# A change to a kernel

A Trainium2 kernel in raw Bass. Each change is traced through the code before it is run; then its result is given, and at the end why.

## The inputs

From the reference program:

~~~python
D_MODEL = 2048
BATCH = 1
SEQ = 512
DEPTH = 1
CHUNK = 64
N_PREV_CHUNKS = 8
BAND = (N_PREV_CHUNKS + 1) * CHUNK
ATTN_HEADS = 8
ATTN_HEAD_DIM = 128
ATTN_WIDTH = ATTN_HEADS * ATTN_HEAD_DIM
REL_CLIP = 128
SSM_WIDTH = D_MODEL // 2
SSM_GROUP = 16
SSM_GROUPS = SSM_WIDTH // SSM_GROUP
SSM_STATE = 64
DT_MIN = 0.001
DT_MAX = 0.1
IN_SPLITS = (ATTN_WIDTH, 2 * ATTN_WIDTH, 3 * ATTN_WIDTH, 3 * ATTN_WIDTH + SSM_WIDTH,
             3 * ATTN_WIDTH + SSM_WIDTH + D_MODEL)
IN_WIDTH = 3 * ATTN_WIDTH + SSM_WIDTH + 2 * D_MODEL
PEER_HEADS = 8
PEER_NKEYS = 128
PEER_EXPERTS = PEER_NKEYS * PEER_NKEYS
PEER_HALF = 128
PEER_QDIM = 2 * PEER_HALF
PEER_TOPK = 16
PEER_BLOCK = 128
PLE_DIM = 256
LN_EPS = 1e-5
kernel_name = "hybrid_chunk_attn_s5_peer_deepnorm"
~~~

The reference program's inputs, by name, type and shape:

~~~text
x: float32 [1, 512, 2048]
p: float32 [1, 1, 512, 256]
ln_in_g: float32 [2048]
ln_in_b: float32 [2048]
w_in: float32 [1, 2048, 8192]
attn_rel_bias: float32 [1, 8, 257]
ssm_lam_re: float32 [1, 64, 64]
ssm_lam_im: float32 [1, 64, 64]
ssm_log_dt: float32 [1, 64]
ssm_b_re: float32 [1, 64, 64, 16]
ssm_b_im: float32 [1, 64, 64, 16]
ssm_c_re: float32 [1, 64, 16, 64]
ssm_c_im: float32 [1, 64, 16, 64]
ssm_d: float32 [1, 64, 16]
w_ssm_glu: float32 [1, 1024, 1024]
w_attn_up: float32 [1, 1024, 2048]
w_ssm_up: float32 [1, 1024, 2048]
w_mix_out: float32 [1, 2048, 2048]
ln1_g: float32 [1, 2048]
ln1_b: float32 [1, 2048]
w_peer_q: float32 [1, 2048, 2048]
peer_sub_keys: float32 [1, 8, 2, 128, 128]
peer_u: float32 [1, 16384, 2048]
peer_v: float32 [1, 16384, 2048]
ple_w_in: float32 [1, 256, 2048]
ple_norm_g: float32 [1, 2048]
ple_w_gate: float32 [1, 2048, 2048]
ln2_g: float32 [1, 2048]
ln2_b: float32 [1, 2048]
~~~

## The kernel

This version passes the check below. Parts that the changes do not touch are left out, as marked.

~~~python
import concourse.bass as bass
import numpy as np
from concourse import mybir
F32 = mybir.dt.float32
F32R = mybir.dt.float32r
U32 = mybir.dt.uint32
ALU = mybir.AluOpType
ACT = mybir.ActivationFunctionType
AX = mybir.AxisListType
P = 128
S = 512
D = 2048
# ... lines 13 to 17 left out
GROUPS, GCH, ST = 64, 16, 64
# ... lines 19 to 25 left out
SB = EB // 4
GATES_AT = 2
U_PLAIN, U_LATE = 16, 12
V_RAWS = 3
TD = TT - 1
SD = TD * P
SB_EARLY = HEADS
PAIRS = SB // 2
T_PART, C_PART = TD - 1, 2
# ... lines 35 to 41 stand in the diff
V_TILES = tuple(T_PART if c == C_PART else TD for c, k in V_SLABS)
V_AT = tuple(sum(V_TILES[:m]) for m in range(9))
# ... lines 44 to 50 stand in the diff
PLE_TURNS = (7, 11, 13, 14)
ROWS = 4
PLE = 256
GLU_ORDER = (0, 4, 5, 1, 6, 7, 2, 3)
LN2_ORDER = (TD,) + tuple(range(TD))
POOL_TILES = ((), (), ())
EPS = 1e-5
ALPHA = 2.0 ** 0.25
SCALE = DH ** -0.5
SL = 2048
HALF = SL // 2
# ... lines 62 to 80 left out
BLK_V = BLK_U + U_PLAIN + U_LATE
FAST = (N_U - U_PLAIN - U_LATE) // 2
# ... lines 83 to 87 left out
RAW_V = RAW_LATE + U_LATE // 2
# ... lines 89 to 100 left out
def cmul(eng, o_re, o_im, a, b, ta, tb, minus_im=False):
# ... lines 102 to 104 left out
    eng.tensor_tensor(o_re, ta, tb, ALU.subtract)
# ... lines 106 to 109 left out
    if minus_im:
        last = eng.scalar_tensor_tensor(o_im, ta, -1.0, tb, ALU.mult, ALU.subtract)
    else:
        last = eng.tensor_tensor(o_im, ta, tb, ALU.add)
    eng.drain()
    return last
def build_trunk(nc, x, p_t, vecs, weights, band_ext, lam_re, lam_im, log_dt, b_in, c_in, d_skip,
                keys_t, ple_w, out):
    kb = 1024
    base = 1152
    ring_at, a_at = base, base + 48 * kb
    c_at = a_at + 64 * kb
    k_at = c_at + 32 * kb
    w_at = k_at + 2 * kb
    def sb(name, shape, at, dt=F32):
        return nc.alloc_sbuf_tensor_at(name, shape, dt, offset=int(at))
    def w(name, shape, at_kb, dt=F32):
        return sb(name, shape, w_at + at_kb * kb, dt)
    raw = [sb(f"raw{i}", [P, SL], ring_at + 8 * kb * i) for i in range(2)]
    whi = [sb(f"whi{i}", [P, SL], ring_at + 16 * kb + 8 * kb * i, F32R) for i in range(2)]
    wlo = [sb(f"wlo{i}", [P, SL], ring_at + 32 * kb + 8 * kb * i, F32R) for i in range(2)]
    h0_hi = sb("h0_hi", [P, DC, S], a_at, F32R)
    h0_lo = sb("h0_lo", [P, DC, S], a_at + 32 * kb, F32R)
# ... lines 133 to 186 left out
    ya_hi = sb("ya_hi", [P, WC, S], a_at, F32R)
    ya_lo = sb("ya_lo", [P, WC, S], a_at + 16 * kb, F32R)
    y2_hi = sb("y2_hi", [P, WC, S], a_at + 32 * kb, F32R)
    y2_lo = sb("y2_lo", [P, WC, S], a_at + 48 * kb, F32R)
    res = sb("res", [P, TT, D], a_at)
    emb = sb("emb", [P, TT, D], a_at + 32 * kb)
# ... lines 193 to 229 left out
    pos = sb("pos", [P, TT, PICKS], c_at + 24 * kb, U32)
    pos_a = sb("pos_a", [P, TT, PICKS], c_at, U32)
    pos_b = sb("pos_b", [P, TT, PICKS], c_at + 2 * kb, U32)
    pos_af = sb("pos_af", [P, TT, PICKS], c_at + 4 * kb)
    pos_bf = sb("pos_bf", [P, TT, PICKS], c_at + 6 * kb)
    eq_a = sb("eq_a", [P, TT, TOPK, TOPK], c_at + 8 * kb)
    eq_b = sb("eq_b", [P, TT, TOPK, TOPK], c_at + 12 * kb)
    place_f = sb("place_f", [P, TD, PICKS], c_at + 16 * kb)
    place_u = sb("place_u", [P, TD, PICKS], c_at + 18 * kb, U32)
    part_f = sb("part_f", [P, PICKS], c_at)
    act_in = [sb(f"act_in{k}", [P, 4, SD], a_at + (32 + 12 * k) * kb) for k in range(2)]
    gate_in = [sb(f"gate_in{k}", [P, 4, SD], a_at + (38 + 12 * k) * kb) for k in range(2)]
# ... lines 242 to 246 left out
    row = [sb("row0", [P, D], a_at + 56 * kb)] + [w(f"row{i}", [P, D], 8 * (i - 1)) for i in range(1, ROWS)]
    def block_sb(name, at, dt=F32):
        return sb(name, [P, HALF], at, dt)
    x_raw = [sb(f"x_raw{i}", [P, SL], a_at + (48 + 8 * i) * kb) for i in range(2)]
# ... lines 251 to 256 left out
    t_at = [a_at + 48 * kb, a_at, a_at + 16 * kb, a_at + 32 * kb]
# ... lines 258 to 267 left out
    zeros = w("zeros", [P, SD], 66)
    expert_f = w("expert_f", [P, PICKS], 66)
    expert_u = w("expert_u", [P, PICKS], 66.5, U32)
    cell_f = w("cell_f", [P, PICKS], 67)
    cell_u = w("cell_u", [P, PICKS], 67.5, U32)
    gate_p = w("gate_p", [P, PICKS], 68)
    act_p = w("act_p", [P, PICKS], 68.5)
    gate_c = sb("gate_c", [P, PICKS], k_at + 512)
# ... lines 276 to 281 stand in the diff
    ln2_b = w("ln2_b", [P, D], 0)
    ps = [nc.alloc_psum_tensor(f"bank{i}", [P, S], F32) for i in range(8)]
    ps_p, ps_s, ps_t, ps_x, ps_y = ps[0:2], ps[2:4], ps[4:6], ps[6], ps[7]
# ... lines 285 to 290 stand in the diff
    def ple_bank(q):
        return ps[4 + q % 4] if q < 8 else ps[6 + q % 2]
    def dram(name, shape):
        return nc.dram_tensor(name, shape, F32, kind="Internal").ap()
    h0_d = dram("h0_d", [TT, P, D])
    res_d = dram("res_d", [TT, P, D])
    h12_d = dram("h12_d", [2, P, WC, HN])
    gate_d = dram("gate_d", [2 * DC, P, S])
# ... lines 299 to 312 left out
    hi_made, lo_made, blk_done, evac = sm("hi_made"), sm("lo_made"), sm("blk_done"), sm("evac")
# ... lines 314 to 346 left out
    gate_placed = [sm(f"gate_placed{t}") for t in range(TD)]
    act_stored = [sm("act_stored0"), sm("act_stored1")]
    aux_landed = [sm(f"aux_landed{q}") for q in range(4)]
    ew_made, v_done, v_added = sm("ew_made"), sm("v_done"), sm("v_added")
# ... lines 351 to 357 left out
    dve_lo_made = sm("dve_lo_made")
    v_landed = [sm(f"v_landed{i}") for i in range(V_RAWS)]
# ... lines 360 to 384 left out
    with block:
# ... lines 386 to 394 left out
        def _(sp):
            def load_slab(n, slot):
                sp.wait_ge(lo_made, 2 * n + 1)
                sp.dma_start(raw[slot][:, :], weights[bass.ds(n, 1), :, :].rearrange("a p n -> (a p) n")
                             ).then_inc(raw_landed[slot], 16)
# ... lines 400 to 418 left out
            with sp.Fori(0, HEADS) as i:
# ... lines 420 to 452 left out
            with sp.Fori(AT_GLU // 2 + 1, AT_UP // 2) as j:
                for s in range(2):
                    load_slab(2 * j + s, s)
            with sp.Fori(AT_UP // 2, AT_OUT // 2) as j:
# ... lines 457 to 483 left out
            with sp.Fori(AT_Q // 2 + 1, AT_GATE // 2) as j:
# ... lines 485 to 518 left out
            with sp.Fori(0, FAST_G - 1) as g:
# ... lines 520 to 526 left out
            def load_late(n):
                sp.wait_ge(dve_lo_made, n - 2 + 1)
                sp.dma_start(raw[n % 2][:, :],
                             weights[bass.ds(AT_V - U_LATE + n, 1), :, :].rearrange("a p n -> (a p) n")
# ... lines 531 to 538 left out
            for t in range(TD):
                sp.wait_ge(gate_placed[t], 16 * PICKS)
# ... lines 541 to 562 left out
            load_late(U_LATE)
            def expert_slab(n, landed):
                c, k = V_SLABS[n % 8]
                sp.dma_start(v_raw[n % V_RAWS][:, :],
                             weights[bass.ds(AT_V + 8 * (n // 8) + 4 * k + c, 1), :, :].rearrange("a p n -> (a p) n")
                             ).then_inc(landed, 16)
            def load_expert_slab(J, m):
                n = 8 * J + m
                if n >= V_RAWS:
                    sp.wait_ge(dve_lo_made, U_LATE + n - V_RAWS + 1)
                expert_slab(n, v_landed[n % V_RAWS])
            sp.wait_ge(dve_lo_made, U_LATE)
            expert_slab(1, raw_landed[1])
            AUX_AT = {3: 0, 6: 1, 7: 2, 9: 3}
            def expert_pair(J, more, follows):
                for m in range(2, 10 if follows else 8):
                    load_expert_slab(J + m // 8, m % 8)
                    if more and m in AUX_AT:
                        q = AUX_AT[m]
                        sp.wait_ge(ew_mul, 4 * J + q + 1)
                        load_aux(J + 2, q)
                    if m == 4 and not follows:
                        sp.wait_ge(row_used, PICKS - ROWS + 2)
                        sp.dma_start(ln2_g[:, :], row(5)).then_inc(ln2_landed, 16)
                        sp.dma_start(ln2_b[:, :], row(6)).then_inc(ln2_landed, 16)
            for h in range(2):
                sp.wait_ge(act_stored[h], 48 * (EB // 2) + 16)
            for J in range(PAIRS - 2):
                expert_pair(J, True, True)
            expert_pair(PAIRS - 2, False, True)
            expert_pair(PAIRS - 1, False, False)
            for nth, t in enumerate(LN2_ORDER):
                for half, at in enumerate((slice(0, D),) if nth < TD else (slice(0, HALF), slice(HALF, D))):
# ... lines 596 to 600 left out
        def _(pool):
# ... lines 602 to 610 left out
            for counter, credits in ((evac, 2), (mt_turned, 2), (mt_used, 2), (v_added, V_EACH), (blk_done, 1),
                                     (ef_made, 1), (max_made, 1), (pv_done, 1),
                                     (glu_made, 1), (merged, 1), (ew_made, 1), (v_done, 1), (g_stored[0], 16),
# ... lines 614 to 644 left out
            def low_part(j, slot):
                for half in range(2):
                    part = slice(half * HALF, (half + 1) * HALF)
                    pool.wait_ge(hi_made, 4 * j + 2 * slot + half + 1)
                    pool.tensor_tensor(wlo[slot][:, part], raw[slot][:, part],
                                       whi[slot][:, part].bitcast(F32), ALU.subtract).then_inc(lo_made, 1)
            low_part(0, 0)
# ... lines 652 to 730 left out
            for k in range(PICKS):
# ... lines 732 to 738 left out
                if k + 8 < PICKS:
# ... lines 740 to 743 left out
        def _(act):
            copy = ACT.Copy
# ... lines 746 to 755 left out
            def turned_hi(t):
                for g in range(4):
                    act.wait_ge(turned, 4 * t + g + 1)
                    act.activation(h1_hi[:, 4 * g:4 * g + 4, t * P:(t + 1) * P],
                                   turn_bank(t, g)[:, :].rearrange("p (c t) -> p c t", c=4), copy).then_inc(turn_hi, 1)
# ... lines 761 to 766 left out
            def first_hi(slot, half):
                act.wait_ge(raw_landed[slot], 16)
                part = slice(half * HALF, (half + 1) * HALF)
                act.activation(whi[slot][:, part], raw[slot][:, part], copy).then_inc(hi_made, 1)
            for t in range(TT):
                std_of(0, t)
                act.wait_ge(rstd_ready, t + 1)
                for part in (slice(0, D),) if t < TD else (slice(512 * n, 512 * (n + 1)) for n in range(4)):
                    act.activation(xt[:, t, part], xt[:, t, part], copy, scale=rstd[:, t:t + 1]).then_inc(x_normed, 1)
                if t == 2:
                    act.wait_ge(b_turned, 1)
                    act.activation(b_cols[:, :], ps[0][:, 0:DC], copy).then_inc(b_cols_made, 1)
# ... lines 779 to 788 left out
            act.wait_ge(x_normed, TD + 4)
            for t in range(TT):
                act.dma_start(h0_d[t], xt[:, t, :]).then_inc(h0_stored, 16)
            def ssm_hi(c):
                act.activation(ys_hi[:, c, :], y_ssm[:, c, :], copy).then_inc(split_hi_made, 1)
            def head(i, begins, ends=False):
                def split_next(b):
                    nxt = b + 1
                    slot = nxt % 2
                    act.wait_ge(raw_landed[slot], 16 * (4 * i + nxt // 2 + 1))
                    act.wait_ge(blk_done, 8 * i + b + 1)
                    for half in range(2):
                        cols = slice(half * HALF, (half + 1) * HALF)
                        act.activation(whi[slot][:, cols], raw[slot][:, cols], copy).then_inc(hi_made, 1)
# ... lines 803 to 807 left out
                def store_gate(j):
                    act.wait_ge(g_stored[j % 2], 16 * (2 * i + j // 2 + 1))
                    act.activation(g_out[j % 2][:, :], ps_p[j % 2][:, :], copy)
# ... lines 811 to 818 left out
                def s5_out():
                    act.wait_ge(y_done, i + 1)
                    act.activation(y_sc[:, :, :], ps_x[:, :].rearrange("p (g n) -> p g n", n=NC), copy)
                    act.drain()
                    act.dma_start(y_d, y_sc[:, :, :]).then_inc(y_stored, 16)
                if not begins:
# ... lines 825 to 827 left out
                act.activation(u_cs[:, :, :], ps_p[0][:, :].rearrange("p (c s) -> p s c", s=LC), copy)
# ... lines 829 to 831 left out
                act.activation(q_h[:, :], ps_p[1][:, :], copy).then_inc(qkv_made, 1)
                def input_map():
                    act.wait_ge(e_turned, i + 1)
                    for ri in range(2):
                        last = act.activation(in_map[:, ri, :, :],
                                              ps_t[ri][:, :].rearrange("p (q n) -> p q n", q=CB_Q), copy)
                    last.then_inc(in_map_made, 1)
                if not begins:
                    input_map()
                step(2)
                if begins:
                    input_map()
                act.activation(k_h[:, :], ps_p[0][:, :], copy).then_inc(qkv_made, 1)
# ... lines 845 to 849 left out
                act.activation(h_st[:, :, :, 1:], ps_s[0][:, :].rearrange("p (r q n) -> p r q n", r=2, q=CB_Q),
                               copy).then_inc(h_filled, 1)
                step(3)
                act.activation(v_h[:, :], ps_p[1][:, :], copy).then_inc(qkv_made, 1)
# ... lines 854 to 861 left out
                act.activation(v_keys[:, :, :], ps_t[0][:, :].rearrange("p (k n) -> p k n", k=TT),
                               copy).then_inc(v_made, 1)
# ... lines 864 to 869 left out
                for t in range(TT):
                    act.wait_ge(pt_done, TT * i + t + 1)
                    act.activation(prob_t[:, 0:t + 1, t * P:(t + 1) * P],
                                   ps_pt[t][:, 0:(t + 1) * P].rearrange("p (k n) -> p k n", n=P),
                                   copy).then_inc(pt_made, 1)
# ... lines 875 to 898 left out
                act.activation(y_attn[:, bass.ds(i, 1), :], ps_y[:, :].unsqueeze(1), copy).then_inc(branch_made, 1)
            head(0, True)
            with act.Fori(1, HEADS - 1) as i:
# ... lines 902 to 906 left out
            for c in range(0, WC, 2):
                act.activation(ya_hi[:, c:c + 2, :], y_attn[:, c:c + 2, :], copy).then_inc(split_hi_made, 1)
            def next_hi(at, j, s, used_sem, used):
                slot = (s + 1) % 2
                act.wait_ge(raw_landed[slot], 16 * (at // 2 + j + 1 + s))
                act.wait_ge(used_sem, used)
                for half in range(2):
                    part = slice(half * HALF, (half + 1) * HALF)
                    act.activation(whi[slot][:, part], raw[slot][:, part], copy).then_inc(hi_made, 1)
            with act.Fori(0, N_GLU // 2) as j:
# ... lines 917 to 938 left out
            with act.Fori(0, DC // 2 - 1) as j:
                up_pair(j, False)
            up_pair(DC // 2 - 1, True)
            def queries(start, end, more=None):
                with act.Fori(start, end) as j:
                    for s in range(2):
# ... lines 945 to 948 left out
                        act.activation(mt[s][:, :], ps_p[s][:, :], copy).then_inc(evac, 1)
# ... lines 950 to 956 left out
            with act.Fori(1, N_OUT // 2) as j:
                for s in range(2):
                    next_hi(AT_OUT, j, s, blk_done, BLK_OUT + 2 * j + s)
            def embedding_out(q):
                t, c = q // 4, q % 4
                act.wait_ge(pw_done, q + 1)
                act.activation(emb[:, t, c * 512:(c + 1) * 512], ple_bank(q)[:, :], copy).then_inc(pw_evac, 1)
# ... lines 964 to 966 left out
            for t in range(TD):
# ... lines 968 to 970 left out
            normalise_1(TD)
# ... lines 972 to 993 left out
            def expert_hi(slot, landed):
                act.wait_ge(raw_landed[slot], 16 * landed)
                for half in range(2):
                    part = slice(half * HALF, (half + 1) * HALF)
                    act.activation(whi[slot][:, part], raw[slot][:, part], copy).then_inc(hi_made, 1)
# ... lines 999 to 1013 left out
            def experts(j, lasts=False):
                for s in range(4):
# ... lines 1016 to 1023 left out
                    if lasts and s < 2:
                        for n in ((2, 1), (3, 0))[s]:
                            act.wait_ge(t_summed, {2: 1, 1: 2, 3: 3, 0: 4}[n])
                            act.activation(t_hi[n][:, :, :], t_sum[n][:, :, :], copy).then_inc(t_rounded, 1)
            def round_product(k, of):
                act.activation(p_hi[k][:, :], of, copy).then_inc(prod_hi, 1)
# ... lines 1030 to 1049 left out
            def fast_pair(g, h, begins=False, ends=False, lays=True):
                bank = ps[4:8] if h == 0 else ps[0:4]
# ... lines 1052 to 1056 left out
                act.activation(x1[:, :], bank[0][:, 0:HN], copy).then_inc(x1_made, 1)
                if begins:
                    act.wait_ge(t_made, 4)
                    act.activation(h1_hi[:, 0:WC, HN:], t_hi[0][:, :, :], copy)
                    act.activation(h1_lo[:, 0:WC, HN:], t_lo[0][:, :, :], copy).then_inc(t1_moved, 1)
                if not ends:
                    round_quarter(0, ng, nh)
                if not begins:
# ... lines 1065 to 1079 left out
            with act.Fori(0, GATES_AT - 1) as j:
# ... lines 1081 to 1083 left out
            with act.Fori(GATES_AT - 1, U_PLAIN // 4 - 1) as j:
# ... lines 1085 to 1090 left out
            with act.Fori(1, SB - SB_EARLY - U_PLAIN // 4) as g:
# ... lines 1092 to 1095 left out
            with act.Fori(SB - SB_EARLY - U_PLAIN // 4 + 1, FAST_G - 1) as g:
                for h in range(2):
                    fast_pair(g, h, lays=False)
            for h in range(2):
                fast_pair(FAST_G - 1, h, ends=h == 1, lays=False)
            last_out(FAST_G - 1, 1, False)
            with act.Fori(0, U_LATE // 4) as j:
                for s in range(4):
                    n = 4 * j + s
                    act.wait_ge(blk_done, BLK_U + U_PLAIN + n)
                    expert_hi((s + 1) % 2, RAW_LATE + 2 * j + (s + 1) // 2 + 1)
                    expert_out(j + SB - U_LATE // 4, s, BLK_U + U_PLAIN + n, ps_p)
# ... lines 1108 to 1124 stand in the diff
                        act.wait_ge(ew_mul, 4 * J + q + 1)
                        act.activation(ew_hi[nxt][q // 2][:, pair_of(q), :], ew[:, pair_of(q), :], copy
                                       ).then_inc(ew_hi_made, 1)
            for J in range(PAIRS - 1):
                expert_pair(J, (J + 1) % 2, False)
            expert_pair(PAIRS - 1, 0, True)
            for nth, t in enumerate(LN2_ORDER[1:]):
                std_of(2, t, nth + 1)
        @block.tensor
        def _(pe):
            def block_of(bank, slot, n, rhs_hi, rhs_lo, chunk_ready=None, by_dve=None):
                if by_dve is not None:
                    pe.wait_ge(dve_lo_made, by_dve + 1)
                for half in range(2):
                    if by_dve is None:
                        pe.wait_ge(lo_made, 2 * n + half + 4)
                    for c in range(8 * half, 8 * half + 8):
                        cols = slice(c * P, (c + 1) * P)
                        if chunk_ready is not None:
                            chunk_ready(c)
                        pe.matmul(bank[:, :], whi[slot][:, cols], rhs_hi[:, c, :], start=c == 0, stop=False)
                        pe.matmul(bank[:, :], whi[slot][:, cols], rhs_lo[:, c, :], start=False, stop=False)
                        last = pe.matmul(bank[:, :], wlo[slot][:, cols], rhs_hi[:, c, :], start=False,
# ... lines 1148 to 1166 left out
            def wide_group(at, g, banks, left_hi, left_lo, ready=None, by_tile=False):
                for i in range(4):
                    pe.wait_ge(lo_made, 2 * (at + 4 * g + i) + 5)
                    hi, lo = (tile[i % 2][:, :].rearrange("p (s c n) -> p c s n", s=4, c=4) for tile in (whi, wlo))
                    def chunk(t, c):
                        k, rows = 4 * i + c, slice(t * P, (t + 1) * P)
                        bank = banks[t][:, :].rearrange("p (s n) -> p s n", s=4)
                        pe.matmul(bank, left_hi[:, k, rows], hi[:, c, :, :], start=k == 0, stop=False)
                        pe.matmul(bank, left_lo[:, k, rows], hi[:, c, :, :], start=False, stop=False)
                        return pe.matmul(bank, left_hi[:, k, rows], lo[:, c, :, :], start=False, stop=k == DC - 1)
                    if by_tile and i == 3:
                        for t in range(TT):
                            for c in range(4):
                                last = chunk(t, c)
                            last.then_inc(tile_done if t < TD else blk_done, 1)
# ... lines 1182 to 1188 left out
            def turn_x(t, c):
                pe.wait_ge(x_normed, t + 1 if t < TD else TD + 1 + c // 4)
                return pe.transpose(ps[1 + c % TURN_BANKS][:, t * P:(t + 1) * P], xt[:, t, c * P:(c + 1) * P],
                                    ident[:, :])
            def first_block():
                for c in range(DC):
                    if c % 8 == 0:
                        pe.wait_ge(lo_made, c // 8 + 4)
                    cols = slice(c * P, (c + 1) * P)
                    pe.wait_ge(h0_made, c + 1)
                    pe.matmul(ps_p[0][:, :], whi[0][:, cols], h0_hi[:, c, :], start=c == 0, stop=False)
                    pe.matmul(ps_p[0][:, :], whi[0][:, cols], h0_lo[:, c, :], start=False, stop=False)
                    last = pe.matmul(ps_p[0][:, :], wlo[0][:, cols], h0_hi[:, c, :], start=False, stop=c == DC - 1)
# ... lines 1202 to 1207 left out
            for t in range(TT):
# ... lines 1209 to 1211 left out
                for c in range(TURN_BANKS):
                    last = turn_x(t, c)
                    if t == TD:
# ... lines 1215 to 1217 left out
            def head(i, begins, follows):
# ... lines 1219 to 1240 left out
                if not begins:
                    powers()
                blk(2)
                if begins:
# ... lines 1245 to 1297 left out
            with pe.Fori(1, HEADS - 1) as i:
                head(i, False, True)
            head(HEADS - 1, False, False)
            def two_blocks(n, slot, blk, rhs, pieces=False):
                for half in range(2):
# ... lines 1303 to 1306 left out
                    hi, lo = rhs[half]
                    for n_th, c in enumerate(GLU_ORDER if pieces else range(WC)):
                        if pieces:
                            pe.wait_ge(split_lo_made, n_th + 1)
                        part = slice(half * HALF + c * P, half * HALF + (c + 1) * P)
                        pe.matmul(ps_p[half][:, :], whi[slot][:, part], hi[:, c, :], start=n_th == 0, stop=False)
                        pe.matmul(ps_p[half][:, :], whi[slot][:, part], lo[:, c, :], start=False, stop=False)
                        last = pe.matmul(ps_p[half][:, :], wlo[slot][:, part], hi[:, c, :], start=False,
                                         stop=n_th == WC - 1)
                    last.then_inc(blk_done, 1)
            with pe.Fori(0, N_GLU // 2) as j:
# ... lines 1318 to 1320 left out
            with pe.Fori(0, DC // 2) as j:
# ... lines 1322 to 1352 left out
            with pe.Fori(0, DC // 2 - 1) as j:
# ... lines 1354 to 1361 left out
            with pe.Fori(0, 2) as j:
# ... lines 1363 to 1374 left out
            with pe.Fori(0, U_PLAIN // 4) as j:
                experts(j, False)
            def product(region, k, right):
                hi, lo = right
                for c in range(WC):
                    cols = slice(c * P, (c + 1) * P)
                    pe.matmul(region, p_hi[k][:, cols], hi[:, c, :], start=c == 0, stop=False)
                    pe.matmul(region, p_hi[k][:, cols], lo[:, c, :], start=False, stop=False)
                    last = pe.matmul(region, p_lo[k][:, cols], hi[:, c, :], start=False, stop=c == WC - 1)
# ... lines 1384 to 1388 left out
            def fast_pair(g, h, begins=False):
                p_lo_at = 14 * g + 7 * h
                bank = ps[4:8] if h == 0 else ps[0:4]
                pe.wait_ge(outs_added, 14 * g + 7 * h + 7)
                for k, right in enumerate((b_11, t_2, t_3, t_1, b_21, t_4, b_22)):
                    if begins and k == 1:
                        pe.wait_ge(t_made, 4)
                    if begins and k == 3:
# ... lines 1397 to 1402 left out
                    product(bank[k % 4][:, HN * (k // 4):HN * (k // 4 + 1)], k, right)
# ... lines 1404 to 1407 left out
            with pe.Fori(1, FAST_G) as g:
                for h in range(2):
                    fast_pair(g, h)
            pe.wait_ge(h12_back, 32)
            pe.wait_ge(outs_added, 7 * FAST + 13)
            with pe.Fori(0, U_LATE // 4) as j:
                experts(j, True)
            pe.wait_ge(outs_added, 7 * FAST + 14)
# ... lines 1416 to 1421 stand in the diff
                            pe.wait_ge(dve_lo_made, U_LATE + 8 * J + m + 1)
                        if k == 0 and (c, t) in EVAC_WAITS:
                            pe.wait_ge(v_added, V_EACH * J + EVAC_WAITS[c, t])
                        begins = k == 0 and ((c, t) not in KEPT or first)
                        ends = k == 1 and ((c, t) not in KEPT or last)
                        hi, lo = ew_hi[now][k], ew_lo[now][k]
# ... lines 1428 to 1436 stand in the diff
                for m in range(LAST_SLABS if last else 8):
                    if m == 1:
                        pe.wait_ge(ew_made, 4 * J + 5)
                    if first and m == 2:
                        pe.wait_ge(evac, EV_U + U_PLAIN + U_LATE + 2)
                    slab(m, range(V_TILES[m]))
                if last:
                    for k, t in LAST_ORDER:
# ... lines 1445 to 1453 stand in the diff
        def _(dve):
            def tt(o, a, b, op):
                return dve.tensor_tensor(o, a, b, op)
            def quarter(tiles, t, c):
                dve.bn_stats(stat[:, t, c, :], tiles[:, t, c * 512:(c + 1) * 512])
            def variance(t):
                dve.bn_aggr(mv[:, t, :], stat[:, t, :, :].rearrange("p a b -> p (a b)"))
                dve.drain()
# ... lines 1462 to 1476 left out
            def turned_lo():
                for t in range(TT):
                    for g in range(4):
                        dve.wait_ge(turn_hi, 4 * t + g + 1)
                        part = slice(4 * g, 4 * g + 4), slice(t * P, (t + 1) * P)
                        tt(h1_lo[:, part[0], part[1]], turn_bank(t, g)[:, :].rearrange("p (c t) -> p c t", c=4),
                           h1_hi[:, part[0], part[1]].bitcast(F32), ALU.subtract).then_inc(turn_lo, 1)
# ... lines 1484 to 1502 left out
            for part in (TWO_PI_1, TWO_PI_2, TWO_PI_3):
                stt(th, k, -part, th, ALU.mult, ALU.add)
# ... lines 1505 to 1528 left out
            for t in range(TT):
# ... lines 1530 to 1536 left out
                stt(xt[:, t, :], xt[:, t, :], mv[:, t, 0:1], g_in[:, :], ALU.subtract, ALU.mult)
# ... lines 1538 to 1541 left out
            for c in range(DC):
                dve.wait_ge(h0_rounded, c + 1)
                stt(h0_lo[:, c, :], ps[1 + c % TURN_BANKS][:, :], b_cols[:, c:c + 1], h0_hi[:, c, :].bitcast(F32), ALU.add,
                    ALU.subtract).then_inc(h0_made, 1)
# ... lines 1546 to 1554 left out
            for lo, n in ((1, 1), (2, 2), (4, 4)):
                by = [pow_up[:, ri, :, lo:lo + 1].to_broadcast([P, QN, n]) for ri in range(2)]
                ta, tb = (in_map[:, 0, z, 0:QN * n].rearrange("p (q n) -> p q n", n=n) for z in range(2))
                cmul(dve, pow_up[:, 0, :, lo + 1:lo + n + 1], pow_up[:, 1, :, lo + 1:lo + n + 1],
# ... lines 1559 to 1564 left out
            with dve.Fori(0, HEADS) as i:
# ... lines 1566 to 1570 left out
                for r in range(2):
                    rows = slice(ST * r, ST * (r + 1))
                    dve.tensor_copy(bb_pair[rows, :, :, r, :], bb[rows, :, sl, :])
# ... lines 1574 to 1601 left out
                for k in range(6):
# ... lines 1603 to 1611 left out
                    tt(ta[:, 0], ta[:, 0], tb[:, 1], ALU.subtract)
# ... lines 1613 to 1616 left out
                for r in range(2):
                    rows = slice(ST * r, ST * (r + 1))
                    dve.memset(h_pair[rows, :, :, 1 - r, :], 0.0)
                    last = dve.tensor_copy(h_pair[rows, :, :, r, :], h_st[rows, :, :, 0:NC])
# ... lines 1621 to 1623 left out
                def bias_and_max(t):
                    n, near = (t + 1) * P, min((t + 1) * P, 2 * P)
                    dve.wait_ge(sc_done, TT * i + t + 1)
                    bank = ps_s[t % 2]
                    dve.scalar_tensor_tensor(prob[:, t, n - near:n], bank[:, n - near:n], SCALE,
                                             band[:, 2 * P - near:], ALU.mult, ALU.add)
                    if n > near:
                        dve.tensor_scalar(prob[:, t, 0:n - near], bank[:, 0:n - near], SCALE, band[:, 0:1],
# ... lines 1632 to 1653 left out
            for n_th, c in enumerate(GLU_ORDER):
# ... lines 1655 to 1661 left out
                tt(ys_lo[:, c, :], y_ssm[:, c, :], ys_hi[:, c, :].bitcast(F32), ALU.subtract).then_inc(split_lo_made, 1)
            for n_th in range(WC // 2):
                at = slice(2 * n_th, 2 * n_th + 2)
                dve.wait_ge(split_hi_made, WC + n_th + 1)
                tt(ya_lo[:, at, :], y_attn[:, at, :], ya_hi[:, at, :].bitcast(F32), ALU.subtract).then_inc(split_lo_made, 1)
            def split(src, hi, lo):
                dve.tensor_copy(hi, src)
                dve.drain()
                return tt(lo, src, hi.bitcast(F32), ALU.subtract)
            with dve.Fori(0, WC // 2) as j:
# ... lines 1672 to 1680 left out
            with dve.Fori(0, DC // 2) as j:
# ... lines 1682 to 1699 left out
            def out_tile(g, t):
                part = res[:, t, 512 * g:512 * (g + 1)]
                dve.scalar_tensor_tensor(part, part, ALPHA, out_banks[g % 2][t][:, :], ALU.mult,
# ... lines 1703 to 1710 left out
            for t in range(TT):
                if t < TD:
# ... lines 1713 to 1726 left out
            scale(1, TD)
# ... lines 1728 to 1748 left out
            def best_keys(first, end):
                with dve.Fori(first, end) as j:
# ... lines 1751 to 1782 left out
            def head_picks(j, embed):
# ... lines 1784 to 1797 left out
                tt(sel_g[:, :, at], top_v[:, :, :], top_v[:, :, 0:1].to_broadcast([P, TT, TOPK]), ALU.subtract)
# ... lines 1799 to 1802 left out
            with dve.Fori(1, RH // 2) as g:
# ... lines 1804 to 1814 left out
            with dve.Fori(0, RH) as j:
# ... lines 1816 to 1835 left out
            dve.tensor_copy(pos[:, 0:TD, :], sel_i[:, 0:TD, :])
            dve.drain()
            dve.tensor_scalar(pos_a[:, 0:TD, :], pos[:, 0:TD, :], 2, None, ALU.logical_shift_right)
            dve.tensor_scalar(pos_b[:, 0:TD, :], pos[:, 0:TD, :], 3, None, ALU.bitwise_and)
            dve.drain()
            dve.tensor_copy(pos_af[:, 0:TD, :], pos_a[:, 0:TD, :])
            dve.tensor_copy(pos_bf[:, 0:TD, :], pos_b[:, 0:TD, :])
            dve.drain()
            dve.scalar_tensor_tensor(place_f[:, :, :], sel_j[:, 0:TD, :], 4.0, pos_bf[:, 0:TD, :], ALU.mult, ALU.add)
            dve.drain()
            dve.scalar_tensor_tensor(place_f[:, :, :], pos_af[:, 0:TD, :], float(4 * P), place_f[:, :, :], ALU.mult,
                                     ALU.add)
            dve.drain()
            for t in range(TD):
# ... lines 1850 to 1853 left out
            dve.tensor_copy(gate_p[:, :], sel_g[:, TD, :])
            dve.scalar_tensor_tensor(expert_f[:, :], sel_i[:, TD, :], float(NK), sel_j[:, TD, :], ALU.mult, ALU.add)
# ... lines 1856 to 1861 left out
            dve.scalar_tensor_tensor(part_f[:, :], sel_i[:, T_PART, :], float(NK), sel_j[:, T_PART, :], ALU.mult, ALU.add)
            dve.drain()
            dve.tensor_copy(part_u[:, :], part_f[:, :]).then_inc(tables_made, 1)
            def weighted(q):
                at = pair_of(q)
                return tt(ew[:, at, :], act_in[q // 2][:, at, :], gate_in[q // 2][:, at, :], ALU.mult)
            def weighted_lo(nxt, q):
                hi, lo, at = ew_hi[nxt][q // 2], ew_lo[nxt][q // 2], pair_of(q)
# ... lines 1870 to 1879 stand in the diff
                dve.drain()
                dve.tensor_copy(ew_hi[0][q // 2][:, pair_of(q), :], ew[:, pair_of(q), :])
                dve.drain()
                weighted_lo(0, q)
            b_11, b_12, b_21, b_22 = ([tile[:, cs, ts].bitcast(F32) for tile in (h1_hi, h1_lo)] for cs, ts in (
                (slice(0, WC), slice(0, HN)), (slice(0, WC), slice(HN, S)), (slice(WC, DC), slice(0, HN)),
                (slice(WC, DC), slice(HN, S))))
            s_1, s_2, s_3, s_4 = (t_sum[n][:, :, :] for n in range(4))
# ... lines 1888 to 1890 left out
            tt(s_3, b_22[0], s_1, ALU.subtract)
            tt(s_1, s_1, b_11[0], ALU.subtract)
# ... lines 1893 to 1899 left out
            tt(s_4, b_21[0], s_2, ALU.subtract)
            dve.drain()
            tt(s_4, s_4, b_21[1], ALU.add).then_inc(t_summed, 1)
            tt(s_1, s_1, b_11[1], ALU.subtract).then_inc(t_summed, 1)
            dve.drain()
            for nth, n in enumerate((2, 1, 3, 0)):
                dve.wait_ge(t_rounded, nth + 1)
                tt(t_lo[n][:, :, :], t_sum[n][:, :, :], t_hi[n][:, :, :].bitcast(F32), ALU.subtract).then_inc(t_made, 1)
            HI_ORDER = (0, 2, 1, 3, 4, 5, 6)
            def product_lo(k, g, h):
# ... lines 1910 to 1913 left out
                tt(p_lo[k][:, :], of, p_hi[k][:, :].bitcast(F32), ALU.subtract).then_inc(prod_lo, 1)
            def sums_2_1(g, h):
# ... lines 1916 to 1919 left out
                tt(p_sum[2][:, :], a11, a21, ALU.subtract).then_inc(summed, 1)
                dve.drain()
                tt(p_sum[1][:, :], a22, p_sum[2][:, :], ALU.subtract).then_inc(summed, 1)
                dve.drain()
            def sums_3_6(g, h):
# ... lines 1925 to 1927 left out
                tt(a21, a12, p_sum[1][:, :], ALU.subtract).then_inc(summed, 1)
                dve.drain()
            def out_12(g, h):
                bank = ps[4:8] if h == 0 else ps[0:4]
                dve.wait_ge(prod_done, 14 * g + 7 * h + 14)
                tt(c_1[:, HN:], u4[:, :], bank[2][:, HN:], ALU.add).then_inc(outs_added, 1)
            def fast_pair(g, h, begins=False, ends=False):
                bank = ps[4:8] if h == 0 else ps[0:4]
                done = 14 * g + 7 * h + 7
                ng, nh = (g, 1) if h == 0 else (g + 1, 0)
                if not begins:
# ... lines 1939 to 1944 left out
                tt(x2[:, :], x1[:, :], bank[1][:, 0:HN], ALU.add).then_inc(outs_added, 1)
                dve.drain()
                dve.wait_ge(prod_done, done + 3)
                tt(u3[:, :], x2[:, :], bank[2][:, 0:HN], ALU.add).then_inc(outs_added, 1)
# ... lines 1949 to 1953 left out
                tt(c_2[:, HN:], u3[:, :], bank[3][:, 0:HN], ALU.add).then_inc(outs_added, 1)
                tt(u4[:, :], x2[:, :], bank[3][:, 0:HN], ALU.add).then_inc(outs_added, 1)
# ... lines 1956 to 1959 left out
                else:
                    low_part_of(0, 0, raw[0])
# ... lines 1962 to 1964 left out
                tt(c_1[:, 0:HN], x1[:, :], bank[0][:, HN:], ALU.add).then_inc(outs_added, 1)
# ... lines 1966 to 1968 left out
                tt(c_2[:, 0:HN], u3[:, :], bank[1][:, HN:], ALU.add).then_inc(outs_added, 1)
# ... lines 1970 to 1981 left out
            with dve.Fori(1, FAST_G - 1) as g:
# ... lines 1983 to 1987 left out
            for n in range(1, 3):
                low_part_of(n, n % 2, raw[n % 2])
            for p in range(8):
                low_part_of(3 + p, (3 + p) % 2, raw[(3 + p) % 2])
# ... lines 1992 to 1994 left out
            low_part_of(U_LATE - 1, (U_LATE - 1) % 2, raw[(U_LATE - 1) % 2])
            low_part(0, 0)
            dve.wait_ge(res_back, 16 * TT)
            def evacuate(J, c, t, m, done):
                dve.wait_ge(v_done, V_AT[8] * J + V_AT[m] + done + 1)
                at = res[:, t, c * 512:(c + 1) * 512]
                tt(at, at, ps[V_BANK[c, t]][:, :], ALU.add).then_inc(v_added, 1)
            rows_added, parts_added = [], []
            def add_row():
                k = len(rows_added)
                if k == PICKS:
                    return
                if k % 8 == 0:
                    dve.wait_ge(act_landed, 16 * (k + 8))
                    at = slice(k, k + 8)
                    tt(act_p[:, at], act_p[:, at], gate_p[:, at], ALU.mult)
                dve.drain()
                dve.wait_ge(row_landed[k % ROWS], 16 * (k // ROWS + 1))
                dve.scalar_tensor_tensor(res[:, TD, :], row[k % ROWS][:, :], act_p[:, k:k + 1], res[:, TD, :],
                                         ALU.mult, ALU.add).then_inc(row_used, 1)
                rows_added.append(k)
            def pick_part():
                k = len(parts_added)
                if k == PICKS:
                    return
                dve.wait_ge(part_landed[k % ROWS], 16 * (k // ROWS + 1))
                dve.scalar_tensor_tensor(picked[:, :], part_row[k % ROWS][:, 512:], gate_c[:, k:k + 1], ident[:, :],
                                         ALU.mult, ALU.mult, accum_out=w_c[:, k:k + 1])
            def add_part():
                k = len(parts_added)
                if k == PICKS:
                    return
                dve.drain()
                at = res[:, T_PART, 512 * C_PART:512 * (C_PART + 1)]
                dve.scalar_tensor_tensor(at, part_row[k % ROWS][:, 0:512], w_c[:, k:k + 1], at, ALU.mult, ALU.add
                                         ).then_inc(part_used, 1)
                parts_added.append(k)
# ... lines 2032 to 2037 left out
            for J in range(PAIRS - 1):
                nxt = (J + 1) % 2
                if J > 0:
                    add_row()
                    pick_part()
                low_part(J, 1)
                if J > 0:
                    evacuate(J - 1, 3, 2, 7, 3)
                    add_part()
                make_weights(J, nxt, 0)
                if J > 0:
                    add_row()
                    pick_part()
                low_part(J, 2)
                split_weights(J, nxt, 0)
                evacuate(J, 0, 0, 1, 1)
                if J > 0:
                    add_part()
                evacuate(J, 0, 1, 1, 2)
                if J > 0:
                    add_row()
                    pick_part()
                low_part(J, 3)
                if J > 0:
                    add_part()
                make_weights(J, nxt, 1)
                add_row()
                pick_part()
                low_part(J, 4)
                evacuate(J, 0, 2, 1, 3)
                add_part()
                split_weights(J, nxt, 1)
                add_row()
                pick_part()
                low_part(J, 5)
                evacuate(J, 1, 0, 4, 1)
                make_weights(J, nxt, 2)
                add_part()
                evacuate(J, 1, 1, 4, 2)
                add_row()
                low_part(J, 6)
                add_row()
                pick_part()
                low_part(J, 7)
                evacuate(J, 1, 2, 4, 3)
                split_weights(J, nxt, 2)
                make_weights(J, nxt, 3)
                add_part()
                add_row()
                pick_part()
                low_part(J + 1, 0)
                split_weights(J, nxt, 3)
                add_part()
                pick_part()
                if J in ROW_EXTRA:
                    add_row()
                add_part()
                if J in PART_EXTRA:
                    pick_part()
                    add_part()
                dve.drain()
            J = PAIRS - 1
            def stats(c, tiles=range(TD)):
                dve.drain()
                for t in tiles:
                    quarter(res, t, c)
            def centre(t):
                dve.scalar_tensor_tensor(res[:, t, :], res[:, t, :], mv[:, t, 0:1], ln2_g[:, :], ALU.subtract, ALU.mult)
            def finish(t, nth):
                dve.wait_ge(std_ready, 2 * TT + nth + 1)
                dve.reciprocal(rstd[:, t:t + 1], std[:, t:t + 1])
                dve.drain()
                dve.scalar_tensor_tensor(res[:, t, :], res[:, t, :], rstd[:, t:t + 1], ln2_b[:, :], ALU.mult, ALU.add
                                         ).then_inc(h_ready, 1)
            def add_both(n):
                for _ in range(n):
                    add_row()
                    pick_part()
                    add_part()
            add_both(1)
            low_part(J, 1)
# ... lines 2119 to 2155 stand in the diff
                evacuate(J, 3, t, 6, done)
                dve.drain()
# ... lines 2158 to 2164 stand in the diff
            centre(1)
            finish(1, 2)
            last_quarter(2, 6)
            centre(2)
            dve.wait_ge(std_ready, 2 * TT + TT)
            dve.reciprocal(rstd[:, 2:3], std[:, 2:3])
            dve.drain()
            for half in range(2):
# ... lines 2173 to 2177 left out
def _slabs(i):
    order = [b for h in range(HEADS)
             for b in (24 + h, h, 8 + h, 16 + h, 32 + 4 * h, 33 + 4 * h, 34 + 4 * h, 35 + 4 * h)]
    parts = [_blocks(i["w_in"][0], DC)[order].reshape(N_IN, P, SL)]
    glu = _blocks(i["w_ssm_glu"][0], WC).reshape(N_GLU, 2, P, HALF).transpose(0, 2, 1, 3)
    parts.append(glu.reshape(N_GLU, P, SL))
    up = np.stack([_blocks(i["w_attn_up"][0], WC), _blocks(i["w_ssm_up"][0], WC)], 1)
    parts.append(up.transpose(0, 2, 1, 3, 4).reshape(N_UP, P, SL))
    for name in ("w_mix_out", "w_peer_q", "ple_w_gate"):
        parts.append(_blocks(i[name][0], DC).reshape(DC, P, SL))
    parts.append(i["peer_u"][0].reshape(EB, P, DC, P).transpose(0, 3, 2, 1).reshape(N_U, P, SL))
    parts.append(i["peer_v"][0].reshape(SB, 4, P, 4, 512).transpose(0, 3, 2, 1, 4).reshape(N_V, P, SL))
# ... lines 2190 to 2222 left out
~~~

## The check

Each version is built for the chip and then run in the instruction-level simulator with its race detector on. The run must end, and the outputs must be finite and agree with the reference within bounds. A version can fail by a data race, a semaphore race, a deadlock, NaN or inf, wrong values, a read of memory that it has not written, or a refusal by the build. The simulator fills memory that was never written with NaN and refuses most reads of bytes that still belong to an earlier tile.

## Change 1, to the kernel above

~~~diff
--- before.py
+++ after.py
@@ -35,7 +35,7 @@
 V_SLABS = ((0, 0), (0, 1), (2, 0), (1, 0), (1, 1), (2, 1), (3, 0), (3, 1))
 LAST_SLABS = 6
 EW_MUL_AT = ((0,), (), (), (1,), (2,), (), (3,), ())
-LAST_ORDER = ((0, 0), (0, 1), (1, 0), (1, 1), (0, 2), (1, 2))
+LAST_ORDER = ((0, 0), (1, 0), (0, 1), (1, 1), (0, 2), (1, 2))
 KEPT = ((2, 0), (2, 1), (3, 0), (3, 1))
 V_BANK = {(0, 0): 4, (0, 1): 5, (0, 2): 6, (1, 0): 7, (1, 1): 4, (1, 2): 5, (2, 0): 2, (2, 1): 3,
           (3, 0): 0, (3, 1): 1, (3, 2): 7}
@@ -44,7 +44,7 @@
 V_EVACS = ((0, 0), (0, 1), (0, 2), (1, 0), (1, 1), (1, 2), (3, 2))
 V_EACH = len(V_EVACS)
 EVAC_WAITS = {(0, 0): 5, (0, 1): 6, (1, 0): 7, (1, 1): 8, (1, 2): 9, (3, 2): 11}
-ROW_EXTRA = PART_EXTRA = (2, 4, 6, 8, 10)
+ROW_EXTRA = PART_EXTRA = (1, 3, 4, 6, 7, 9, 10, 12)
 PART_W = 512 + P
 PICKS = RH * TOPK
 TURN_BANKS = 7
@@ -276,6 +276,8 @@
     w_c = w("w_c", [P, PICKS], 69.25)
     part_u = w("part_u", [P, PICKS], 76.25, U32)
     part_row = [w(f"part{i}", [P, PART_W], 30 + 2.5 * i) for i in range(ROWS)]
+    end_hi = whi + [sb("whi2", [P, SL], a_at + 32 * kb, F32R)]
+    end_lo = wlo + [sb("wlo2", [P, SL], a_at + 40 * kb, F32R)]
     v_raw = raw + [w("raw2", [P, SL], 40)]
     picked = sb("picked", [P, P], c_at + 30 * kb)
     ln2_g = sb("ln2_g", [P, D], a_at + 56 * kb)
@@ -285,6 +287,8 @@
     ps_u = ps[2:4]
     out_banks = [ps[4:8], ps[0:4]]
     gate_banks = [[ps[b] for b in (2, 3, 6, 7)], [ps[b] for b in (0, 1, 4, 5)]]
+    def weight_slot(m, last):
+        return {LAST_SLABS: 2, LAST_SLABS + 1: 0}.get(m, m % 2) if last else m % 2
     def turn_bank(t, g):
         return ps[(4 * t + g) % 6]
     ps_pt = [ps_t[0], ps_t[1], ps_s[0], ps_s[1]]
@@ -1108,17 +1112,18 @@
             def expert_pair(J, nxt, last):
                 for m in range(7 if last else 8):
                     n = 8 * J + m + 1
-                    slot, raw_n = n % 2, v_raw[n % V_RAWS]
+                    slot, raw_n = weight_slot(m + 1, last), v_raw[n % V_RAWS]
                     if n < 2:
                         act.wait_ge(raw_landed[n], 16 * (RAW_V + 1))
                     else:
                         act.wait_ge(v_landed[n % V_RAWS], 16 * ((n - 2) // V_RAWS + 1))
-                    act.wait_ge(v_done, V_AT[8] * J + V_AT[m] + 1)
+                    if slot < 2:
+                        act.wait_ge(v_done, V_AT[8] * J + V_AT[LAST_SLABS - 1 if last and m == LAST_SLABS else m] + 1)
                     for half in range(2):
                         part = slice(half * HALF, (half + 1) * HALF)
-                        act.activation(whi[slot][:, part], raw_n[:, part], copy).then_inc(hi_made, 1)
+                        act.activation(end_hi[slot][:, part], raw_n[:, part], copy).then_inc(hi_made, 1)
                     if last:
-                        if m == 4:
+                        if m == 2:
                             std_of(2, TD, 0)
                         continue
                     for q in EW_MUL_AT[m]:
@@ -1416,6 +1421,7 @@
             def expert_pair(J, now, first=False, last=False):
                 def slab(m, tiles):
                     c, k = V_SLABS[m]
+                    slot = weight_slot(m, last)
                     for t in tiles:
                         bank = ps[V_BANK[c, t]]
                         if t == 0:
@@ -1428,9 +1434,9 @@
                         for b in range(4):
                             rows = slice(t * P, (t + 1) * P)
                             cols = slice(b * 512, (b + 1) * 512)
-                            pe.matmul(bank[:, :], hi[:, b, rows], whi[m % 2][:, cols], start=begins and b == 0, stop=False)
-                            pe.matmul(bank[:, :], hi[:, b, rows], wlo[m % 2][:, cols], start=False, stop=False)
-                            last_of = pe.matmul(bank[:, :], lo[:, b, rows], whi[m % 2][:, cols], start=False,
+                            pe.matmul(bank[:, :], hi[:, b, rows], end_hi[slot][:, cols], start=begins and b == 0, stop=False)
+                            pe.matmul(bank[:, :], hi[:, b, rows], end_lo[slot][:, cols], start=False, stop=False)
+                            last_of = pe.matmul(bank[:, :], lo[:, b, rows], end_hi[slot][:, cols], start=False,
                                                 stop=ends and b == 3)
                         last_of.then_inc(v_done, 1)
                 pe.wait_ge(ew_made, 4 * J + 3)
@@ -1445,9 +1451,8 @@
                         slab(LAST_SLABS + k, (t,))
             expert_pair(0, 0, first=True)
             expert_pair(1, 1)
-            with pe.Fori(1, PAIRS // 2 - 1) as j:
-                for z in range(2):
-                    expert_pair(2 * j + z, z)
+            for J in range(2, PAIRS - 2):
+                expert_pair(J, J % 2)
             expert_pair(PAIRS - 2, 0)
             expert_pair(PAIRS - 1, 1, last=True)
         @block.vector
@@ -1870,10 +1875,10 @@
                 tt(lo[:, at, :], ew[:, at, :], hi[:, at, :].bitcast(F32), ALU.subtract).then_inc(ew_made, 1)
             def low_part_of(n, slot, raw_at):
                 dve.wait_ge(hi_made, HI_LATE + 2 * n + 2)
-                tt(wlo[slot][:, :], raw_at[:, :], whi[slot][:, :].bitcast(F32), ALU.subtract).then_inc(dve_lo_made, 1)
+                tt(end_lo[slot][:, :], raw_at[:, :], end_hi[slot][:, :].bitcast(F32), ALU.subtract).then_inc(dve_lo_made, 1)
             def low_part(J, m):
                 n = 8 * J + m
-                low_part_of(U_LATE + n, n % 2, v_raw[n % V_RAWS])
+                low_part_of(U_LATE + n, weight_slot(m, J == PAIRS - 1), v_raw[n % V_RAWS])
             def first_weights(q):
                 dve.wait_ge(aux_landed[q], 32)
                 weighted(q)
@@ -2119,37 +2124,30 @@
             evacuate(J - 1, 3, 2, 7, 3)
             add_both(1)
             low_part(J, 2)
-            add_both(1)
+            add_both(PICKS - len(rows_added))
             evacuate(J, 0, 0, 1, 1)
             evacuate(J, 0, 1, 1, 2)
-            add_row()
-            low_part(J, 3)
-            pick_part()
-            add_part()
-            add_row()
-            low_part(J, 4)
-            pick_part()
-            add_part()
-            add_both(PICKS - len(rows_added))
-            evacuate(J, 0, 2, 1, 3)
             dve.drain()
             for c in range(4):
                 quarter(res, TD, c)
             dve.drain()
             variance(TD)
-            low_part(J, 5)
-            stats(0)
+            low_part(J, 3)
+            evacuate(J, 0, 2, 1, 3)
+            low_part(J, 4)
             dve.wait_ge(ln2_landed, 32)
             centre(TD)
+            low_part(J, 5)
             evacuate(J, 1, 0, 4, 1)
             evacuate(J, 1, 1, 4, 2)
+            finish(TD, 0)
             low_part(J, 6)
-            finish(TD, 0)
+            stats(0)
             quarter(res, T_PART, C_PART)
             evacuate(J, 1, 2, 4, 3)
+            low_part(J, 7)
             stats(1)
             evacuate(J, 2, 0, 5, 1)
-            low_part(J, 7)
             evacuate(J, 2, 1, 5, 2)
             stats(2, range(T_PART))
             def last_quarter(t, done):
@@ -2158,7 +2156,7 @@
                 quarter(res, t, 3)
                 dve.drain()
                 variance(t)
-            last_quarter(0, 3)
+            last_quarter(0, 2)
             centre(0)
             last_quarter(1, 4)
             finish(0, 1)
~~~

### Trace

1. The diff in order.
- `LAST_ORDER` swaps entries 2 and 3: order of PE work on banks 0 and 1 and of `v_done` in the last pair.
- `ROW_EXTRA`/`PART_EXTRA`: five extra picks become eight, touching `row`, `part_row`, `row_used`, `part_used`.
- `end_hi`/`end_lo`: third weight slot, whi2 at a_at+32K, wlo2 at a_at+40K, 8 KiB each.
- `weight_slot`: in the last pair, slab 6 uses slot 2 and slab 7 uses slot 0.
- ACT: new slot, `v_done` wait dropped for slot 2 and altered for slab 7; `std_of(2, TD, 0)` moves from m=4 to m=2.
- PE: operands from `end_hi`/`end_lo`; `Fori` unrolled.
- DVE: `low_part` uses the slot; the last pair is reordered; `last_quarter(0, 3)` becomes `(0, 2)`.

2. Constants. SB=32, PAIRS=16. `V_TILES` = (3,3,2,3,3,2,3,3), so `V_AT` = 0,3,6,8,11,14,16,19,22. `v_done` has a credit of 1, which explains each `+ 1`.

3. LAST_ORDER. After slabs 0–5 there are 16 increments. The next are (6,t0)=1, (7,t0)=2, (6,t1)=3, (7,t1)=4, (6,t2)=5, (7,t2)=6. The evacuations wait for `done` = 2, 4 and 6, which match slab 7 of tiles 0, 1 and 2. Does the DVE read of bank 0 meet a PE write to bank 0? After done=2, PE goes to bank 1; after 4 it goes to bank 7 for (3,2). `V_BANK` separates them.

4. Bank 7 for (3,2): PE waits `v_added` 7J+11, which with credit 7 is the fourth evacuation of this pair. The DVE order is (0,0),(0,1),(0,2),(1,0),(1,1),(1,2), unchanged, so the fourth is (1,0), the previous user of bank 7. (1,1) waits 7J+8 for (0,0) on bank 4, and (1,2) waits 7J+9 for (0,1) on bank 5. These hold.

5. Whose bytes are a_at+32K to 48K? `act_in0` is 32–38, `gate_in0` 38–44, `act_in1` 44–50, `gate_in1` 50–56; `res` ends at 32K; `ln2_g` starts at 56K. Could a late aux load or a weights read still touch them? The last `load_aux` is `J + 2` with J=13, so data of pair 15. It is read by `make_weights` with J=14. ACT in pair 14 passes `act.wait_ge(ew_mul, 4 * J + q + 1)` for q=0 to 3 (`EW_MUL_AT` lists all four), up to 60, before pair 15 begins. So ACT's whi2 write comes after every multiply that read the region, and those multiplies came after their loads landed. DVE writes wlo2 itself, later in its own queue and after `dve.drain()`. `emb`, which spans 32–64K, belongs to an earlier phase, as the aux buffers already overwrite it. The places of `ew`, `ew_hi` and `ew_lo` are left out, yet they are live beside `act_in` in every pair, so they cannot sit on it.

6. First write of slot 2 before its read. ACT writes `end_hi[2]` and increments `hi_made`; DVE waits `HI_LATE + 2 * n + 2`, writes `end_lo[2]` and increments `dve_lo_made`; PE waits `U_LATE + 8 * J + m + 1` at t=0. With m=6, (0,0) comes first in `LAST_ORDER`; m=7 waits in (1,0), before its later tiles. Both tensors are F32R and written by rounding engines, like slots 0 and 1.

7. Slot reuse in pair 15 gives slabs 0..7 the slots 0,1,0,1,0,1,2,0. ACT m=4 (slab 5, slot 1) waits V_AT[4]=11: slabs 0–3 finished, and slab 3 held slot 1. m=5 (slab 6) needs no earlier PE reader. m=6 (slab 7, slot 0) waits V_AT[5]=14: slabs 0–4 finished, and slab 4 held slot 0. DVE inherits that through `hi_made` before it overwrites `wlo[0]`. For other pairs m+1=8 gives slot 0, equal to n%2. `low_part(J + 1, 0)` with J+1=15 gives slot 0 as well.

8. Raw buffers stay `n % V_RAWS`; the order of `low_part` is still 0..7, so SP's waits on `dve_lo_made` keep their meaning.

9. Unrolled PE loop. `Fori(1, 7)` with z in 0,1 gave J=2..13; `range(2, 14)` gives the same, with `J % 2` equal to z. `expert_pair(14, 0)` and `(15, 1)` follow.

10. Pick counts. J=0 has 5 rows and 5 parts; J=1..14 have 8 each, so 117. The eight extras all lie in 1..12: 125. `add_both(1)` twice gives 127 and `add_both(PICKS - len(rows_added))` adds the last. Every `pick_part` is followed by its `add_part` before the next pick, extras included, so both lists reach 128. Rows lead parts by at most 2, as in pairs that already had an extra. Pool's gather loop is left out in part, but the per-slot waits count k, not J.

11. Deadlock walk of pair 15. DVE: low1, evacuation (3,2) of pair 14, low2, all picks, (0,0), (0,1). Those need slab 1, which needs lo1. Then `variance(TD)`, which needs only the drained `res[TD]`. ACT has made hi3 (slabs 0,1 finished) and sits in `std_of` until that variance; DVE needs nothing newer from ACT first. Then low3, (0,2) from slab 1, and low4 with hi4 after slab 2 (lo2 made). `ln2_landed`: SP issues it after load 4, which needs lo1, and after `row_used` 126, met before. Rows 124 and 125 held slots 0 and 1, so `ln2_g` and `ln2_b` overwrite used rows.

12. Continued. low5 needs hi5, hence slab 3, hence lo3 and evacuations (0,0), (0,1): made. (1,0), (1,1) need slab 4 and lo4: made. `finish(TD, 0)` needs the standard deviation ACT did after hi3. low6 needs hi6 only. (1,2) needs slab 4. low7 needs slabs 0–4. (2,0), (2,1) need slab 5, with lo5 made. No cycle appears.

13. Same-engine hazards on DVE. The Trainium skill's VectorE page warns that pipeline flush alone does not order a read after a write. Last `add_row`/`add_part` to `quarter(res, TD, c)`: an explicit `dve.drain()` follows the two evacuations. The quarters are drained before `variance`, which drains before `centre(TD)` reads `mv`. `centre(TD)` to `finish`: `finish` drains before its read of `res`. `stats(0)` begins with a drain after (0,2); `quarter(res, 2, 2)` is behind that drain and the last part. `stats(1)` drains after (1,2), and `stats(2, range(2))` after (2,1). Tile 2 thus has quarters 0,1,2 and then 3 from `last_quarter(2, 6)`.

14. Weighing. The riskiest access is ACT's unguarded write to whi2 over the aux buffers; the pair-14 waits on `ew_mul` close it, and no PE reader of slot 2 exists before. The reordered tail keeps evacuation counts, drains and waits consistent. Remaining doubt is in left-out lines (Pool's gathers, names already in use). The forecast is a pass.

Verdict before the run: it passes the check (chance of passing: 90 in 100).

### Result

The version passed the check. It also gave the right result on a Trainium2 chip.

## Why change 1 passed

A near version failed with a data race:

~~~text
RaceCondition: Single-core race (core 0)
WRITE(whi1_52) without proper synchronization with prior op READ(whi1_52) which is PE instruction #17048, but this WRITE is only synchronized with PE instructions through #17033.
Prior Instruction I-12462 :  PE Matmult out=[dt.float32@bank3_set:[[512, 128], [1, 512]]] in=[dt.float32r@whi1_52_set:[[2048, 128], [1, 512]], dt.float32r@ew_lo01_177_set+128:[[1536, 128], [1, 128]]] start_tensor_calc=False stop_tensor_calc=False tile_size=(128, 128) tile_position=(0, 0) 
[cut]
~~~

From that version to this one:

~~~diff
--- before.py
+++ after.py
@@ -1119,5 +1119,5 @@
                         act.wait_ge(v_landed[n % V_RAWS], 16 * ((n - 2) // V_RAWS + 1))
                     if slot < 2:
-                        act.wait_ge(v_done, V_AT[8] * J + V_AT[LAST_SLABS - 1 if m == LAST_SLABS else m] + 1)
+                        act.wait_ge(v_done, V_AT[8] * J + V_AT[LAST_SLABS - 1 if last and m == LAST_SLABS else m] + 1)
                     for half in range(2):
                         part = slice(half * HALF, (half + 1) * HALF)
~~~

The most fragile place is ACT's guard before it overwrites a high-part slot. In an ordinary pair, m == 6 writes slab 7 into slot 1, which slab 5 used. `V_AT` is 0, 3, 6, 8, 11, 14, 16, 19, 22. The wait must therefore reach `V_AT[6]`, 16 finished tiles. In the last pair slab 7 goes to slot 0, last used by slab 4, so `V_AT[5]`, 14, is enough. The expression `V_AT[LAST_SLABS - 1 if last and m == LAST_SLABS else m]` chooses between the two.

The near version lacked `last and`, so every pair waited for only 14. The message names an unsynchronised write to `whi1_52` against a PE read into `bank3` with `ew_lo` at +128. That is `V_BANK[(2, 1)] = 3`, tile 1: slab 5. The read takes columns 0 to 511 against the low weights, so it is that slab's 15th matmul. The gap from #17033 to #17048 is 15, which puts the synchronised point at the end of slab 4. The message does not print the writer; it is likely ACT's activation for slab 7 of an ordinary pair.

The deciding rule comes from the code, with the message confirming it: a slot's overwrite must wait for the last matmul that reads it.

The trace in hindsight. The forecast was right. Step 7 decided the slot question, but only for pair 15; for other pairs it checked just "m+1=8 gives slot 0". It never tested m == 6 there, where the wait must stay at 16 and `last and` keeps it so. The near version broke exactly there.

Step 5 is false in "live beside `act_in` in every pair": `make_weights` runs only for J = 0 to 14, so pair 15 has no live `act_in`. Pair 15's weights are made beside it in J = 14. The placing of `ew`, `ew_hi` and `ew_lo` rested on left-out lines, as did Pool's gathers in step 10. The pass settles both doubts for the simulator, and the separate chip run gave the right result.

To carry over. When a special case for the last iteration remaps a buffer slot and changes its guard, recompute the guard for the ordinary iterations at the same index too, naming each slot's last reader.
